# Folding the modulation accumulator inside the attention head loop: one full-width transpose through a different scratch buffer

A Trainium2 kernel in raw Bass, reviewed for correctness before it was run.

## The reference

~~~python
import math
import jax, jax.numpy as jnp
from jax import lax
import numpy as np
D_MODEL = 1024
BATCH = 1
SEQ = 512
DEPTH = 1
CHUNK = 64
Q_BLOCK = 128
PLE_DIM = 256
D_MIX = D_MODEL
D_ATTN = D_MIX // 2
D_CONV = D_MIX - D_ATTN
N_HEADS_A = 4
HEAD_DIM_V = D_ATTN // N_HEADS_A
HEAD_DIM_QK = HEAD_DIM_V // 2
CONV_WIDTH = 3
N_IN_PARTS = 8
D_IN = 4 * D_ATTN + 4 * D_CONV
EPS = 1e-6
SUBLN_EPS = 1e-5
def rms_norm(x, gain, eps=EPS):
    xf = x.astype(jnp.float32)
    y = xf * lax.rsqrt(jnp.mean(xf * xf, axis=-1, keepdims=True) + eps)
    return (y * gain.astype(jnp.float32)).astype(x.dtype)
def alibi_slopes(n_heads):
    return jnp.exp2(-8.0 * jnp.arange(1, n_heads + 1, dtype=jnp.float32) / n_heads)
def diff_attention(q, k, v, lam, slopes):
    seq = q.shape[1]
    scale = HEAD_DIM_QK ** -0.5
    outs = []
    for q0 in range(0, seq, Q_BLOCK):
        k_end = q0 + Q_BLOCK
        t = jnp.arange(q0, k_end)
        s = jnp.arange(k_end)
        scores = jnp.einsum('bqhmd,bkhmd->bhmqk', q[:, q0:k_end], k[:, :k_end]).astype(jnp.float32) * scale
        dist = jnp.abs(t[:, None] - s[None, :]).astype(jnp.float32)
        allowed = (s[None, :] // CHUNK) <= (t[:, None] // CHUNK)
        bias = jnp.where(allowed[None], -slopes[:, None, None] * dist[None], -jnp.inf)
        probs = jax.nn.softmax(scores + bias[None, :, None], axis=-1)
        weights = probs[:, :, 0] - lam * probs[:, :, 1]
        outs.append(jnp.einsum('bhqk,bkhd->bqhd', weights.astype(v.dtype), v[:, :k_end]))
    return jnp.concatenate(outs, axis=1)
def first_inputs(seed: int = 0) -> dict:
    key = jax.random.key(seed)
    ks = jax.random.split(key, 16)
    f32 = jnp.float32
    x = jax.random.normal(ks[0], (BATCH, SEQ, D_MODEL), f32)
    p = jax.random.normal(ks[1], (DEPTH, BATCH, SEQ, PLE_DIM), f32)
    pre_norm_gain = 1.0 + 0.02 * jax.random.normal(ks[2], (DEPTH, D_MODEL), f32)
    w_in = jax.random.normal(ks[3], (DEPTH, D_MODEL, D_IN), f32) * D_MODEL ** -0.5
    lambda_q1 = 0.1 * jax.random.normal(ks[4], (DEPTH, HEAD_DIM_QK), f32)
    lambda_k1 = 0.1 * jax.random.normal(ks[5], (DEPTH, HEAD_DIM_QK), f32)
    lambda_q2 = 0.1 * jax.random.normal(ks[6], (DEPTH, HEAD_DIM_QK), f32)
    lambda_k2 = 0.1 * jax.random.normal(ks[7], (DEPTH, HEAD_DIM_QK), f32)
    subln_gain = 1.0 + 0.02 * jax.random.normal(ks[8], (DEPTH, HEAD_DIM_V), f32)
    conv_w = jax.random.normal(ks[9], (DEPTH, CONV_WIDTH, D_CONV), f32) * CONV_WIDTH ** -0.5
    w_out = jax.random.normal(ks[10], (DEPTH, D_MIX, D_MODEL), f32) * D_MIX ** -0.5
    post_norm_gain = 1.0 + 0.02 * jax.random.normal(ks[11], (DEPTH, D_MODEL), f32)
    w_ple_proj = jax.random.normal(ks[12], (DEPTH, PLE_DIM, D_MODEL), f32) * PLE_DIM ** -0.5
    ple_norm_gain = 1.0 + 0.02 * jax.random.normal(ks[13], (DEPTH, D_MODEL), f32)
    w_ple_gate = jax.random.normal(ks[14], (DEPTH, D_MODEL, D_MODEL), f32) * D_MODEL ** -0.5
    return {"x": x, "p": p, "pre_norm_gain": pre_norm_gain, "w_in": w_in,
            "lambda_q1": lambda_q1, "lambda_k1": lambda_k1, "lambda_q2": lambda_q2,
            "lambda_k2": lambda_k2, "subln_gain": subln_gain, "conv_w": conv_w,
            "w_out": w_out, "post_norm_gain": post_norm_gain, "w_ple_proj": w_ple_proj,
            "ple_norm_gain": ple_norm_gain, "w_ple_gate": w_ple_gate}
def first_block(x, p, pre_norm_gain, w_in, lambda_q1, lambda_k1, lambda_q2, lambda_k2,
              subln_gain, conv_w, w_out, post_norm_gain, w_ple_proj, ple_norm_gain, w_ple_gate):
    bsz, seq, _ = x.shape
    slopes = alibi_slopes(N_HEADS_A)
    for i in range(DEPTH):
        lambda_init = 0.8 - 0.6 * math.exp(-0.3 * i)
        h = rms_norm(x, pre_norm_gain[i])
        proj = h @ w_in[i]
        q, k, v, z_a, b_gate, c_gate, u, z_c = jnp.split(proj, N_IN_PARTS, axis=-1)
        q = q.reshape(bsz, seq, N_HEADS_A, 2, HEAD_DIM_QK)
        k = k.reshape(bsz, seq, N_HEADS_A, 2, HEAD_DIM_QK)
        v = v.reshape(bsz, seq, N_HEADS_A, HEAD_DIM_V)
        lam = (jnp.exp(jnp.sum((lambda_q1[i] * lambda_k1[i]).astype(jnp.float32)))
               - jnp.exp(jnp.sum((lambda_q2[i] * lambda_k2[i]).astype(jnp.float32)))
               + lambda_init)
        attn = diff_attention(q, k, v, lam, slopes)
        attn = rms_norm(attn, subln_gain[i], SUBLN_EPS) * (1.0 - lambda_init)
        attn = attn.reshape(bsz, seq, D_ATTN) * jax.nn.silu(z_a)
        g = c_gate * u
        g_pad = jnp.pad(g, ((0, 0), (CONV_WIDTH - 1, 0), (0, 0)))
        conv = conv_w[i, 0] * g_pad[:, 0:seq]
        for j in range(1, CONV_WIDTH):
            conv = conv + conv_w[i, j] * g_pad[:, j:j + seq]
        conv_out = b_gate * conv * jax.nn.silu(z_c)
        mixed = jnp.concatenate([attn, conv_out], axis=-1) @ w_out[i]
        x = x + rms_norm(mixed, post_norm_gain[i])
        e = rms_norm(p[i] @ w_ple_proj[i], ple_norm_gain[i])
        x = x + jax.nn.sigmoid(x @ w_ple_gate[i]) * e
    return x
DEPTH_2 = 2
N_MIXERS = 2
FOURIER_GROUPS = 4
FOURIER_GROUP_DIM = D_MODEL // FOURIER_GROUPS
RET_HEADS = 4
RET_QK_DIM = D_MODEL // RET_HEADS
RET_V_DIM = 2 * RET_QK_DIM
RET_CHUNK = 128
ROPE_BASE = 10000.0
D_FF = -(-8 * D_MODEL // (3 * 256)) * 256
def rmsnorm(x, g):
    xf = x.astype(jnp.float32)
    y = xf * lax.rsqrt(jnp.mean(xf * xf, axis=-1, keepdims=True) + EPS)
    return (y * g.astype(jnp.float32)).astype(x.dtype)
def modulate(h, shift, scale):
    return h * (1.0 + scale[:, None, :]) + shift[:, None, :]
def fourier_mixer(h, w_o):
    B, S, D = h.shape
    hg = h.astype(jnp.float32).reshape(B, S, FOURIER_GROUPS, FOURIER_GROUP_DIM)
    f = jnp.fft.fftn(hg, axes=(1, 3), norm="ortho").real.astype(h.dtype)
    return f.reshape(B, S, D) @ w_o
def rotary(x, pos):
    half = x.shape[-1] // 2
    inv_freq = ROPE_BASE ** (-jnp.arange(half, dtype=jnp.float32) / half)
    ang = pos[:, None] * inv_freq[None, :]
    cos, sin = jnp.cos(ang), jnp.sin(ang)
    x1, x2 = x[..., :half], x[..., half:]
    return jnp.concatenate([x1 * cos - x2 * sin, x1 * sin + x2 * cos], axis=-1)
def chunk_retention(q, k, v, log_gamma, inclusive):
    B, H, S, dk = q.shape
    dv = v.shape[-1]
    C = RET_CHUNK
    N = S // C
    to_chunks = lambda a: jnp.moveaxis(a.reshape(B, H, N, C, a.shape[-1]), 2, 0)
    qc, kc, vc = to_chunks(q), to_chunks(k), to_chunks(v)
    t = jnp.arange(C)
    diff = t[:, None] - t[None, :]
    mask = (diff >= 0) if inclusive else (diff > 0)
    lg = log_gamma.astype(jnp.float32)[:, None, None]
    dmask = jnp.where(mask, jnp.exp(jnp.where(mask, diff, 0).astype(jnp.float32) * lg), 0.0)
    tf = t.astype(jnp.float32)[None, :, None]
    q_decay = jnp.exp((tf + 1.0) * lg)
    k_decay = jnp.exp((C - 1.0 - tf) * lg)
    chunk_decay = jnp.exp(C * lg)
    def step(R, xs):
        qb, kb, vb = xs
        scores = jnp.einsum('bhtd,bhsd->bhts', qb, kb) * dmask
        inner = jnp.einsum('bhts,bhsv->bhtv', scores, vb)
        cross = jnp.einsum('bhtd,bhdv->bhtv', qb, R) * q_decay
        R = R * chunk_decay + jnp.einsum('bhsd,bhsv->bhdv', kb * k_decay, vb)
        return R, inner + cross
    R0 = jnp.zeros((B, H, dk, dv), jnp.float32)
    _, out = lax.scan(step, R0, (qc, kc, vc))
    return jnp.moveaxis(out, 0, 2).reshape(B, H, S, dv)
def retention_mixer(h, w_in, w_out, log_g_fwd, log_g_bwd):
    B, S, _ = h.shape
    H, dk, dv = RET_HEADS, RET_QK_DIM, RET_V_DIM
    proj = h @ w_in
    q, k, v, g = jnp.split(proj, [H * dk, 2 * H * dk, 2 * H * dk + H * dv], axis=-1)
    heads = lambda a, d: a.astype(jnp.float32).reshape(B, S, H, d).transpose(0, 2, 1, 3)
    pos = jnp.arange(S, dtype=jnp.float32)
    q = rotary(heads(q, dk), pos)
    k = rotary(heads(k, dk), pos) * (dk ** -0.5)
    v = heads(v, dv)
    y_fwd = chunk_retention(q, k, v, log_g_fwd, True)
    flip = lambda a: jnp.flip(a, axis=2)
    y_bwd = flip(chunk_retention(flip(q), flip(k), flip(v), log_g_bwd, False))
    y = y_fwd + y_bwd
    mu = jnp.mean(y, axis=-1, keepdims=True)
    var = jnp.mean(jnp.square(y - mu), axis=-1, keepdims=True)
    y = (y - mu) * lax.rsqrt(var + EPS)
    y = y.transpose(0, 2, 1, 3).reshape(B, S, H * dv).astype(h.dtype)
    return (jax.nn.silu(g) * y) @ w_out
def swiglu(h, w_in, w_out):
    gate, up = jnp.split(h @ w_in, 2, axis=-1)
    return (jax.nn.silu(gate) * up) @ w_out
def second_inputs(seed: int = 0) -> dict:
    key = jax.random.key(seed)
    ks = jax.random.split(key, 14)
    D, F = D_MODEL, D_FF
    n_four = len(range(0, DEPTH_2, N_MIXERS))
    n_ret = len(range(1, DEPTH_2, N_MIXERS))
    ret_in_w = 2 * RET_HEADS * RET_QK_DIM + 2 * RET_HEADS * RET_V_DIM
    ret_v_w = RET_HEADS * RET_V_DIM
    nrm = lambda k, shape, s: jax.random.normal(k, shape, jnp.float32) * s
    return {
        "x": nrm(ks[0], (BATCH, SEQ, D), 1.0),
        "c": nrm(ks[1], (BATCH, D), 1.0),
        "w_ada": nrm(ks[2], (DEPTH_2, D, 6 * D), 0.5 * D ** -0.5),
        "b_ada": nrm(ks[3], (DEPTH_2, 6 * D), 0.01),
        "norm_mix_g": 1.0 + nrm(ks[4], (DEPTH_2, D), 0.02),
        "norm_ffn_g": 1.0 + nrm(ks[5], (DEPTH_2, D), 0.02),
        "w_fourier_out": nrm(ks[6], (n_four, D, D), D ** -0.5),
        "w_ret_in": nrm(ks[7], (n_ret, D, ret_in_w), D ** -0.5),
        "w_ret_out": nrm(ks[8], (n_ret, ret_v_w, D), ret_v_w ** -0.5),
        "w_ffn_in": nrm(ks[9], (DEPTH_2, D, 2 * F), D ** -0.5),
        "w_ffn_out": nrm(ks[10], (DEPTH_2, F, D), F ** -0.5),
        "final_norm_g": 1.0 + nrm(ks[11], (D,), 0.02),
        "w_ada_final": nrm(ks[12], (D, 2 * D), 0.5 * D ** -0.5),
        "b_ada_final": nrm(ks[13], (2 * D,), 0.01),
    }
def second_block(x, c, w_ada, b_ada, norm_mix_g, norm_ffn_g, w_fourier_out, w_ret_in, w_ret_out,
              w_ffn_in, w_ffn_out, final_norm_g, w_ada_final, b_ada_final):
    hidx = jnp.arange(RET_HEADS, dtype=jnp.float32)
    log_g_fwd = jnp.log1p(-jnp.exp2(-5.0 - hidx))
    log_g_bwd = jnp.flip(log_g_fwd)
    c_act = jax.nn.silu(c)
    for i in range(DEPTH_2):
        mod = c_act @ w_ada[i] + b_ada[i]
        sh1, sc1, g1, sh2, sc2, g2 = jnp.split(mod, 6, axis=-1)
        h = modulate(rmsnorm(x, norm_mix_g[i]), sh1, sc1)
        j = i // N_MIXERS
        if i % N_MIXERS == 0:
            m = fourier_mixer(h, w_fourier_out[j])
        else:
            m = retention_mixer(h, w_ret_in[j], w_ret_out[j], log_g_fwd, log_g_bwd)
        x = x + g1[:, None, :] * m
        h = modulate(rmsnorm(x, norm_ffn_g[i]), sh2, sc2)
        x = x + g2[:, None, :] * swiglu(h, w_ffn_in[i], w_ffn_out[i])
    shf, scf = jnp.split(c_act @ w_ada_final + b_ada_final, 2, axis=-1)
    return modulate(rmsnorm(x, final_norm_g), shf, scf)
def setup_inputs(seed=0):
    out = dict(first_inputs(seed))
    for name, value in second_inputs(seed + 1).items():
        if name != "x":
            out[name + "_2"] = value
    return out
def reference(
    x, p, pre_norm_gain, w_in, lambda_q1, lambda_k1, lambda_q2, lambda_k2, subln_gain, conv_w,
    w_out, post_norm_gain, w_ple_proj, ple_norm_gain, w_ple_gate, c_2, w_ada_2, b_ada_2,
    norm_mix_g_2, norm_ffn_g_2, w_fourier_out_2, w_ret_in_2, w_ret_out_2, w_ffn_in_2,
    w_ffn_out_2, final_norm_g_2, w_ada_final_2, b_ada_final_2,
):
    x = first_block(
        x, p, pre_norm_gain, w_in, lambda_q1, lambda_k1, lambda_q2, lambda_k2, subln_gain,
        conv_w, w_out, post_norm_gain, w_ple_proj, ple_norm_gain, w_ple_gate,
    )
    return second_block(
        x, c_2, w_ada_2, b_ada_2, norm_mix_g_2, norm_ffn_g_2, w_fourier_out_2, w_ret_in_2,
        w_ret_out_2, w_ffn_in_2, w_ffn_out_2, final_norm_g_2, w_ada_final_2, b_ada_final_2,
    )
_drawn_inputs = setup_inputs
def setup_inputs(seed=0):
    import zlib
    import numpy as np
    out = dict(_drawn_inputs(seed))
    spreads = {}
    factors = {'lambda_k1': 4.164,
     'lambda_q2': 4.39,
     'subln_gain': 6.354,
     'post_norm_gain': 4.275,
     'ple_norm_gain': 7.597,
     'b_ada_2': 5.312,
     'norm_mix_g_2': 44.333,
     'norm_ffn_g_2': 8.0,
     'final_norm_g_2': 8.049,
     'b_ada_final_2': 4.289}
    for name, (base, spread) in spreads.items():
        noise = np.random.default_rng([zlib.crc32(name.encode()), seed]).standard_normal(out[name].shape)
        drawn = base * np.exp(spread * noise) if base else spread * noise
        out[name] = __import__('jax').numpy.asarray(drawn.astype(out[name].dtype))
    for name, factor in factors.items():
        out[name] = (out[name] * factor).astype(out[name].dtype)
    return out
~~~

## The kernel before

This version failed with a data race:

~~~text
RaceCondition: Single-core race (core 0)
WRITE(scr) without proper synchronization with prior op READ(scr) which is DVE instruction #107, but this WRITE is only synchronized with DVE instructions through #106.
Prior Instruction I-2524 : DVE TensorReduce wait:S[dve_link]>=R[DVE_tmp_2521] out=[dt.float32@scr_set+7264:[[9216, 128], [1, 16]]] in=[dt.float32@scr_set+7680:[[9216, 128], [32, 16], [1, 32]]] op=AluOpType.add axis=AxisListType.X 
Current Instruction I-2525 : DVE StreamTranspose out=[dt.float32@scr_set+7680:[[9216, 128], [1, 512]]] in=[dt.float32@ada_acc_set+512:[[1024, 128], [1, 512]]]  update:S[dve_link]++1
~~~

Parts that the change does not touch are left out, as marked.

~~~python
import concourse.bass as bass
from concourse import mybir
from contextlib import ExitStack
P = 128
S = 512
D = 1024
KD = D // P
NH = 4
FF = 2816
FT = FF // P
NF = S // 2 + 2
HALF = (12, FT - 12)
TB = S // P
RING = 4
QUARTERS = 4
QW = 1024 // QUARTERS
LAM_INIT = 0.2
HT = S // 2
KH = 4
WARM = 11
SPLIT = {4: (6, 7), 5: (7,), 6: (4, 5, 6, 7), 7: (7,)}
SPLIT_AT = {4: 0, 5: 2, 6: 3, 7: 7}
MIDDLE = {4: 4, 5: 4, 6: 6, 7: 4}
N_ADA = 14
ADA_RING = 2
ADA_LAG = 6
COL = {}
NCOL = 0
# ... lines 29 to 42 left out
ATT_KS = (0, 1, 2, 4, 5, 6, 7, 3)
CH = {}
# ... lines 45 to 51 left out
N_CHUNK = _c
TI = {}
# ... lines 54 to 60 left out
BANK, TURN = [], []
# ... lines 62 to 75 left out
AUX = {}
# ... lines 77 to 95 left out
def build(nc, W, ADA, XT, PT, COLS, DIST, ROPE, DECAY, OUT):
    fp32, f32r = mybir.dt.float32, mybir.dt.float32r
    ALU, ACT, AX = mybir.AluOpType, mybir.ActivationFunctionType, mybir.AxisListType
    ctx = ExitStack()
    with ctx:
        def sb(name, shape, dt=fp32):
            return ctx.enter_context(nc.sbuf_tensor(name, shape, dt))
        def sem(name):
            return ctx.enter_context(nc.semaphore(name))
        w_raw = sb("w_raw", [P, RING, 1024])
        w_hi = sb("w_hi", [P, RING, 1024], f32r)
        w_lo = sb("w_lo", [P, RING, 1024], f32r)
        ada_raw = sb("ada_raw", [P, ADA_RING, 1024])
        ada_acc = sb("ada_acc", [P, 1024])
        X = sb("X", [P, KD, S])
        a_hi = sb("a_hi", [P, KD, S], f32r)
        a_lo = sb("a_lo", [P, KD, S], f32r)
        b_hi = sb("b_hi", [P, 12, S], f32r)
        b_lo = sb("b_lo", [P, 12, S], f32r)
        sq = sb("sq", [P, 2, S])
        sqsum = sb("sqsum", [P, S])
        rinv = sb("rinv", [P, S])
        tmp = sb("tmp", [P, 2, S])
        cols = sb("cols", [P, NCOL])
        ones_r = sb("ones_r", [P, P], f32r)
        ones = ones_r[:, :].bitcast(fp32)
        small = sb("small", [P, 72])
        mod = sb("mod", [P, N_ADA * KD])
        gs = sb("gs", [P, 5 * KD])
        rcol = sb("rcol", [P, TB])
        shift_hl = sb("shift_hl", [P, KD, 2], f32r)
        corr = sb("corr", [P, 2 * NH])
        scr = sb("scr", [P, 9216])
        banks = ctx.enter_context(nc.psum_tensor("banks", [P, 8, 512], fp32))
        aux = banks[:, 7, :]
        early_cols = slice(0, COL["b_ada"])
        other_cols = slice(COL["b_ada"], NCOL)
        ident = cols[:, COL["ident"]:COL["ident"] + P]
        fold, ada_part = ident[:, 0:32], ident[:, 32:64]
        zero, eps6, eps5, neglam, gsub = (small[:, n:n + 1] for n in range(5))
        lamv = small[:, 6:8]
        mx, nmx, rsum, rrec, c1 = (small[:, n:n + 2] for n in (8, 10, 12, 14, 16))
        lamp = small[:, 18:20]
        cact = small[:, 24:32]
        ctanh = small[:, 32:40]
        gple = small[:, 40:48]
        vsum, vmean = small[:, 51:55], small[:, 55:59]
        ada_col = small[:, 64:72]
        but0, minus_but0, flip = (small[:, n:n + 1] for n in (48, 49, 50))
        def area(n, k=1):
            v = scr[:, n * S:(n + k) * S]
            return v if k == 1 else v.rearrange("p (k s) -> p k s", k=k)
        Q, K, VB, ZA, dist, bias = (area(n) for n in range(6))
        SC = area(6, 4).rearrange("p (u m) s -> p u m s", m=2)
        WT = area(10, 2)
        CG = area(12)
        G = scr[:, 13 * S:14 * S + 2]
        lamt = scr[:, 15 * S:15 * S + 256]
        head_turned, head_fold, head_part = area(15), scr[:, 14 * S + 64:14 * S + 96], scr[:, 14 * S + 96:14 * S + 128]
        MIX, E = area(0, 8), area(8, 8)
        PV = scr[:, 16 * S:18 * S]
        XH, XL = b_hi, b_lo
        RPRE, RPRE2 = area(16), area(17)
        def normed_of(m, part):
            return tmp[:, m % 2, part] if part is FRONT else banks[:, 4 + m % 2, part]
        KQ = ada_raw[:, :, :].rearrange("p a (b s) -> p (a b) s", s=S)
        T2 = area(0, 2)
        SG = area(2, 2)
        HD = area(4, 2)
        TURNED = scr[:, 6 * S:8 * S]
        FM = area(0, 4)
        FU = area(4, 4)
        GG, Y = area(0, 4), area(4, 4)
        COS, SIN = area(8), area(9)
        DEC = scr[:, 10 * S:10 * S + 896]
        RT = area(12, 4)
        VR = area(16, 2)
        raw_in = [sem(f"raw_in{s}") for s in range(RING)]
        whi = sem("whi")
        wlo = sem("wlo")
        w_used = sem("w_used")
        ada_in = [sem(f"ada_in{s}") for s in range(ADA_RING)]
        ada_sum, ada_folded, head_folded = sem("ada_sum"), sem("ada_folded"), sem("head_folded")
        x_in = [sem(f"x_in{m}") for m in range(KD)]
        first_in, first_hi, rest_in = sem("first_in"), sem("first_hi"), sem("rest_in")
        cols_in, p_in, dist_in, rope_in, dec_in = (
            sem(n) for n in ("cols_in", "p_in", "dist_in", "rope_in", "dec_in"))
        const = sem("const")
        link_s = sem("dve_link")
        tile_ready, raw_ready, z_ready = sem("tile_ready"), sem("raw_ready"), sem("z_ready")
        pre_sum = sem("pre_sum")
        bank_read = [sem(f"bank_read{b}") for b in range(7)]
        aux_ready, aux_free = sem("aux_ready"), sem("aux_free")
        sq_ready, sq_added, r_ready = sem("sq_ready"), sem("sq_added"), sem("r_ready")
        res_done = sem("res_done")
        h_ready, h_hi, a_ready = sem("h_ready"), sem("h_hi"), sem("a_ready")
        lam_in, lam_e = sem("lam_in"), sem("lam_e")
        za_t, sc_ready, sc_read, nm_ready, ex_ready, w_ready = (
            sem(n) for n in ("za_t", "sc_ready", "sc_read", "nm_ready", "ex_ready", "w_ready"))
        v_hi, wt_hi, pv_ready, o_copied, o_sq, o_r, o_out, mix_hi, mix_ready = (
            sem(n) for n in ("v_hi", "wt_hi", "pv_ready", "o_copied", "o_sq", "o_r", "o_out", "mix_hi",
                             "mix_ready"))
        zc_t, cv_out = sem("zc_t"), sem("cv_out")
        y_sum, y_rest, sum_hi, sum_lo = (sem(n) for n in ("y_sum", "y_rest", "sum_hi", "sum_lo"))
        p_hi, p_ready = sem("p_hi"), sem("p_ready")
        x_new, xg_hi, xg_ready, e_ready = (sem(n) for n in ("x_new", "xg_hi", "xg_ready", "e_ready"))
        gt_s, xh, xl, shift_hi, shift_ready = (
            sem(n) for n in ("gt_s", "xh", "xl", "shift_hi", "shift_ready"))
        z_hi, f_edge, f_low, f_sum, f_hi, f_ready = (
            sem(n) for n in ("z_hi", "f_edge", "f_low", "f_sum", "f_hi", "f_ready"))
        half_ready, half_read, half_sq, half_sum, half_stats, half_ln, half_r = (
            sem(n) for n in ("half_ready", "half_read", "half_sq", "half_sum", "half_stats", "half_ln", "half_r"))
        half_h, half_hi, half_a, half_scaled, half_done, fin = (
            sem(n) for n in ("half_h", "half_hi", "half_a", "half_scaled", "half_done", "fin"))
# ... lines 210 to 223 left out
        NORMS = dict(pre=0, post=1, ple=2, four=3, ffn0=4, rnorm=5, ffn1=6, final=7)
# ... lines 225 to 228 left out
        FRONT, BACK = slice(0, HT), slice(HT, S)
# ... lines 230 to 239 left out
        def wait_raw(eng, at, t):
            eng.wait_ge(raw_ready, at("tile", t + 1))
        def read_out(ins, t):
            ins.then_inc(bank_read[BANK[t]], 1)
        def wait_read(eng, at, t):
            eng.wait_ge(bank_read[BANK[t]], at("bank", TURN[t] + 1))
# ... lines 246 to 335 left out
        def _(act):
# ... lines 337 to 449 left out
            def weights_hi(at, b):
                n = (b + 1) * P
                act.wait_ge(aux_ready, at("aux", AUX["body"] + 1 + b + 1))
                src = aux[:, 0:min(n, 3 * P)].rearrange("p (s q) -> p s q", q=P)
                ins = act.activation(query_block(b_hi, b), src, ACT.Copy)
                if b == 3:
                    ins = act.activation(key_rows(b_hi)[:, key_row(3)], aux[:, 3 * P:S], ACT.Copy)
                ins.then_inc(wt_hi, 1)
            with act.Fori(0, NH) as i:
                at = At(i, chunk=8, slot=32, tile=8, bank=2, aux=7, unit=4, one=1, two=2, eight=8)
# ... lines 460 to 463 left out
                act.wait_ge(z_ready, at("two", 1))
                act.activation(tmp[:, 1, :], banks[:, 3, :], ACT.Tanh, scale=0.5).then_inc(za_t, 1)
                exps(at, 1)
                act.wait_ge(aux_ready, at("aux", AUX["body"] + 1))
# ... lines 468 to 477 left out
                act.wait_ge(z_ready, at("two", 2))
                act.activation(tmp[:, 1, :], banks[:, 3, :], ACT.Tanh, scale=0.5).then_inc(zc_t, 1)
                act.wait_ge(pv_ready, at("one", 1))
                act.activation(sq[:, 0, :], banks[:, 4, :], ACT.Copy).then_inc(o_copied, 1)
                act.activation(sqsum[:, :], banks[:, 4, :], ACT.Square).then_inc(o_sq, 1)
                act.wait_ge(cv_out, at("one", 1))
                act.activation(b_hi[:, bass.ds(i + 4, 1), :].rearrange("p a s -> p (a s)"), tmp[:, 0, :], ACT.Copy,
                               scale=0.5).then_inc(mix_hi, 1)
                split_w(at, c0 + 11)
                rsqrt(AUX["body"] + 5, P, eps5, o_r, at)
                act.wait_ge(o_out, at("one", 1))
                act.activation(b_hi[:, bass.ds(i, 1), :].rearrange("p a s -> p (a s)"), tmp[:, 0, :],
                               ACT.Copy).then_inc(mix_hi, 1)
            act.dma_start(PV, PT).then_inc(p_in, 16)
# ... lines 492 to 541 left out
            def gate_post(m):
                act.wait_ge(x_new, KD + m + 1)
                dst = banks[:, BANK[t0 + m], :] if m else sqsum[:, :]
                act.activation(dst, X[:, m, :], ACT.Square).then_inc(sq_ready, 1)
                ins = act.activation(XH[:, m, :], X[:, m, :], ACT.Identity, bias=zero,
                                     scale=gs[:, KD + m:KD + m + 1])
                if m:
                    ins.then_inc(xh, 1)
                else:
                    read_out(ins, t0)
            for n in range(8):
                if n not in (3, 7):
# ... lines 554 to 578 left out
            for z in range(2 * NH):
                wait_tile(act, flat, t1 + z)
                for h in range(2):
                    half, tt = slice(2 * P * h, 2 * P * (h + 1)), 2 * (z % 2) + h
                    ins = act.activation(a_hi[:, z, half], banks[:, BANK[t1 + z], half], ACT.Identity, bias=zero,
                                         scale=rcol[:, tt:tt + 1])
                ins.then_inc(z_hi, 1)
                if z == 3:
                    act.wait_ge(aux_ready, AUX["fshift"] + 1)
# ... lines 588 to 659 left out
            swiglu(0, 5, TI["fout"])
            act.dma_start(scr[:, 8 * S:10 * S], ROPE).then_inc(rope_in, 16)
            split_norm(5, 2, AUX["rnorm"], TI["down0b"], vector(6), CH["ret"])
            def keys_queries(at, c, t):
# ... lines 664 to 672 left out
            def head(at, c, t):
# ... lines 674 to 692 left out
                for n in range(4):
                    act.wait_ge(pd, at("four", n + 1))
                    act.activation(b_hi[:, 8 + n, :], tmp[:, n % 2, :], ACT.Copy).then_inc(pd_hi, 1)
                split_w(at, c + 4)
                gate(1, t + 5)
# ... lines 698 to 718 left out
            RB = dict(chunk=16, slot=64, tile=28, bank=4, aux=1, four=4, three=3, one=1)
# ... lines 720 to 738 left out
            front_rsqrt(7)
            def finish(m, scaled, part, done):
                act.wait_ge(scaled, m + 1)
                act.activation(X[:, m, part], X[:, m, part], ACT.Identity, bias=vector(12)(m)).then_inc(done, 1)
            for m in range(2):
                finish(m, half_scaled, FRONT, half_done)
            back_square(7, t0, KD - 1)
            for m in range(2, 4):
                finish(m, half_scaled, FRONT, half_done)
            back_rsqrt(AUX["final"])
            for m in range(4, KD):
                finish(m, half_scaled, FRONT, half_done)
            for m in range(KD - 2):
                finish(m, x_scaled, BACK, x_done)
            act.wait_ge(x_done, KD - 2)
            act.dma_start(OUT[:, 5, BACK], X[:, 5, BACK]).then_inc(out_done, 16)
            act.wait_ge(fin, 2)
            act.dma_start(OUT[:, 7, BACK], X[:, 7, BACK]).then_inc(out_done, 16)
        @block.vector
        def _(dve):
            linked = [0]
            def link(ins, at=flat):
                linked[0] += 1
                ins.then_inc(link_s, 1)
                dve.wait_ge(link_s, at("link", linked[0]))
            steps = [0]
            def ada(at=flat, k=1):
                for _ in range(k):
                    a = steps[0]
                    steps[0] += 1
                    f = a % KD
                    dve.wait_ge(ada_in[a % ADA_RING], at("adaslot", 16 * (a // ADA_RING + 1)))
                    src = ada_raw[:, a % ADA_RING, :]
                    if f == 0:
                        ins = dve.tensor_scalar(ada_acc[:, :], src, cact[:, 0:1], None, ALU.mult)
                    else:
                        dve.wait_ge(ada_sum, at("ada", a))
                        ins = dve.scalar_tensor_tensor(out=ada_acc[:, :], in0=src, scalar=cact[:, f:f + 1],
                                                       in1=ada_acc[:, :], op0=ALU.mult, op1=ALU.add)
                    ins.then_inc(ada_sum, 1)
            def ada_out(u, g, at=flat):
                dve.wait_ge(aux_ready, at("aux", u + 1))
                if at.i is None:
                    dst, b = mod[:, KD * g:KD * g + KD], col("b_ada", KD * g, KD)
                else:
                    dst = mod[:, bass.ds(at("eight", KD * g), KD)]
                    b = cols[:, bass.ds(at("eight", COL["b_ada"] + KD * g), KD)]
                dve.tensor_tensor(dst, aux[:, 0:KD], b, ALU.add).then_inc(aux_free, 1)
            def ada_fold(g, at=flat):
                dve.wait_ge(ada_sum, at("ada", KD * (g + 1)))
                link(dve.transpose(TURNED, ada_acc[:, :]), at)
                dve.tensor_reduce(ada_part, TURNED.rearrange("p (j q) -> p j q", q=32), AX.X,
                                  ALU.add).then_inc(ada_folded, 1)
            def head_ada_fold(at):
                dve.wait_ge(ada_sum, at("ada", KD))
                for h in range(2):
                    link(dve.transpose(head_turned, ada_acc[:, h * S:(h + 1) * S]), at)
                    ins = dve.tensor_reduce(head_part[:, 16 * h:16 * h + 16],
                                            head_turned.rearrange("p (j q) -> p j q", q=32), AX.X, ALU.add)
                ins.then_inc(head_folded, 1)
            def add_square(v, m):
                if m < 1:
                    return
                dve.wait_ge(sq_ready, 8 * v + m + 1)
                if m >= 2:
                    dve.wait_ge(sq_added, added(v) + m - 1)
                dve.tensor_tensor(sqsum[:, :], sqsum[:, :], sq[:, m % 2, :], ALU.add).then_inc(sq_added, 1)
            def front_tile_made(v, m, g):
                dve.wait_ge(half_ready, SPLIT_AT[v] + SPLIT[v].index(m) + 1)
                dve.scalar_tensor_tensor(out=X[:, m, FRONT], in0=front_of(v, m),
                                         scalar=mod[:, KD * g + m:KD * g + m + 1], in1=X[:, m, FRONT],
                                         op0=ALU.mult, op1=ALU.add).then_inc(half_read, 1)
            def back_tile_made(v, t0, m, g):
                wait_tile(dve, flat, t0 + m)
                dve.scalar_tensor_tensor(out=X[:, m, BACK], in0=back_of(t0 + m),
                                         scalar=mod[:, KD * g + m:KD * g + m + 1], in1=X[:, m, BACK],
                                         op0=ALU.mult, op1=ALU.add).then_inc(res_done, 1)
            def add_full(v, t0, m):
                dve.wait_ge(sq_ready, 8 * v + m + 1)
                wait_read(dve, flat, t0 + m - 1)
                read_out(dve.tensor_tensor(sqsum[:, :], sqsum[:, :], banks[:, BANK[t0 + m], :], ALU.add), t0 + m)
            def add_front(v, t0, m):
                n = SPLIT_AT[v] + SPLIT[v].index(m) + 1
                dve.wait_ge(half_sq, n)
                if m == SPLIT[v][0]:
                    wait_read(dve, flat, t0 + m - 1)
                else:
                    dve.wait_ge(half_sum, n - 1)
                dve.tensor_tensor(sqsum[:, FRONT], sqsum[:, FRONT], front_of(v, m), ALU.add).then_inc(half_sum, 1)
            def add_back(v, t0, m):
                dve.wait_ge(sq_ready, 8 * v + m + 1)
                wait_read(dve, flat, t0 + m - 1)
                read_out(dve.tensor_tensor(sqsum[:, BACK], sqsum[:, BACK], back_of(t0 + m), ALU.add), t0 + m)
            def front_end(v, t0, g):
                if v != 6:
                    add_full(v, t0, SPLIT[v][0] - 1)
                for m in SPLIT[v]:
                    front_tile_made(v, m, g)
                    if (v, m) == (6, SPLIT[6][0]):
                        add_full(v, t0, m - 1)
                    add_front(v, t0, m)
            def split_norm(name, v, a, shift, t0, g, gain_of):
                low, full = [half_h, half_hi, half_a], [h_ready, h_hi, a_ready]
                def mult(m, part):
                    base = KH * (a - 1) if part is FRONT else 8 * a
                    up, _, done = low if part is FRONT else full
                    if m >= 2:
                        dve.wait_ge(done, base + m - 1)
                    dve.scalar_tensor_tensor(out=normed_of(m, part), in0=X[:, m, part], scalar=gain_of(m),
                                             in1=rinv[:, part], op0=ALU.mult, op1=ALU.mult).then_inc(up, 1)
                def lo(m, part):
                    base = KH * (a - 1) if part is FRONT else 8 * a
                    _, hi, done = low if part is FRONT else full
                    dve.wait_ge(hi, base + m + 1)
# ... lines 853 to 901 left out
            def residual(at, t, m, g, kept=False):
                wait_tile(dve, at, t)
                ins = dve.scalar_tensor_tensor(out=X[:, m, :], in0=banks[:, BANK[t], :],
                                               scalar=mod[:, KD * g + m:KD * g + m + 1], in1=X[:, m, :],
                                               op0=ALU.mult, op1=ALU.add)
                if kept:
                    ins.then_inc(res_done, 1)
                else:
                    read_out(ins, t)
            def residuals(t0, ms, g, v):
                for m in ms:
# ... lines 913 to 917 left out
            dve.memset(eps5, 1e-5)
            link(dve.memset(tmp[:, 0, 0:P], 1.0))
            dve.tensor_scalar(ones_r[:, :], tmp[:, 0, 0:P], 1.0, None, ALU.mult).then_inc(const, 1)
            for v, row0, rest in ((but0, 0.0, 1.0), (minus_but0, 0.0, -1.0), (flip, 1.0, -1.0)):
                link(dve.memset(v, rest))
# ... lines 923 to 934 left out
            for m in range(KD):
# ... lines 936 to 938 left out
                if m == 3:
# ... lines 940 to 942 left out
                    link(dve.tensor_tensor(lt[:, 0:2, :], lc[:, 0:2, :], lc[:, 2:4, :], ALU.mult))
                    dve.tensor_reduce(lamp, lt[:, 0:2, :], AX.X, ALU.add).then_inc(lam_in, 1)
            add_raw_square(KD - 1, pre_sum)
            dve.wait_ge(lam_e, 1)
            link(dve.tensor_tensor(neglam, lamv[:, 1:2], lamv[:, 0:1], ALU.subtract))
            link(dve.tensor_scalar(neglam, neglam, -LAM_INIT, None, ALU.add))
            link(dve.tensor_scalar(gsub, col("subln"), 0.5 * (1.0 - LAM_INIT), None, ALU.mult))
            link(dve.tensor_scalar(gple, col("ple", 0, KD), 0.5, None, ALU.mult))
            link(dve.memset(G[:, 0:2], 0.0))
            link(dve.tensor_tensor(head_fold, ident[:, 0:32], ident[:, 32:64], ALU.add))
            for n in (2, 3):
                link(dve.tensor_tensor(head_fold, head_fold, ident[:, 32 * n:32 * n + 32], ALU.add))
            dve.wait_ge(r_ready, 1)
            link(dve.tensor_tensor(RPRE2, RPRE, RPRE, ALU.mult))
            dve.wait_ge(lam_e, 2)
            link(dve.tensor_scalar(ctanh, ctanh, 1.0, 0.5, ALU.add, ALU.mult))
            link(dve.tensor_tensor(cact, ctanh, col("c", 0, KD), ALU.mult))
            dve.wait_ge(dist_in, 16)
            t0 = TI["body"]
            A0 = AUX["body"]
            def softmax_a(at, b):
                n = (b + 1) * P
                dve.wait_ge(sc_ready, at("unit", b + 1))
                for m in range(2):
                    dve.scalar_tensor_tensor(out=SC[:, b % 2, m, 0:n], in0=banks[:, 5 + m, 0:n], scalar=0.125,
                                             in1=bias[:, 3 * P - P * b:S], op0=ALU.mult,
                                             op1=ALU.add).then_inc(sc_read, 1)
                dve.wait_ge(sc_read, at("eight", 2 * b + 2))
                link(dve.tensor_reduce(mx, SC[:, b % 2, :, 0:n], AX.X, ALU.max), at)
                dve.tensor_scalar(nmx, mx, -1.0, None, ALU.mult).then_inc(nm_ready, 1)
            def softmax_b(at, b):
                n = (b + 1) * P
                dve.wait_ge(ex_ready, at("eight", 2 * b + 2))
                link(dve.reciprocal(rrec, rsum), at)
                link(dve.tensor_scalar(c1[:, 0:1], rrec[:, 1:2], neglam, None, ALU.mult), at)
                if b >= 2:
                    dve.wait_ge(aux_ready, at("aux", A0 + 1 + b - 2 + 1))
                link(dve.tensor_scalar(WT[:, b % 2, 0:n], SC[:, b % 2, 0, 0:n], rrec[:, 0:1], None, ALU.mult), at)
                dve.scalar_tensor_tensor(out=WT[:, b % 2, 0:n], in0=SC[:, b % 2, 1, 0:n], scalar=c1[:, 0:1],
                                         in1=WT[:, b % 2, 0:n], op0=ALU.mult, op1=ALU.add).then_inc(w_ready, 1)
            def weights_lo(at, b):
                n = (b + 1) * P
                dve.wait_ge(wt_hi, at("unit", b + 1))
                src = aux[:, 0:min(n, 3 * P)].rearrange("p (s q) -> p s q", q=P)
                ins = dve.tensor_tensor(query_block(b_lo, b), src, query_block(b_hi, b).bitcast(fp32), ALU.subtract)
                if b == 3:
                    last = key_row(3)
                    ins = dve.tensor_tensor(key_rows(b_lo)[:, last], aux[:, 3 * P:S],
                                            key_rows(b_hi)[:, last].bitcast(fp32), ALU.subtract)
                ins.then_inc(aux_free, 1)
            def evacuate(at, n, dst, by):
                wait_raw(dve, at, t0 + n)
                read_out(dve.tensor_tensor(dst, banks[:, BANK[t0 + n], :], by, ALU.mult), t0 + n)
            def scale_gate(at, n):
                wait_raw(dve, at, t0 + n)
                bank = banks[:, BANK[t0 + n], :]
                dve.tensor_tensor(bank, bank, RPRE, ALU.mult).then_inc(z_ready, 1)
            base = linked[0]
            per_link = 1 + 4 * 4 + 4 + 1 + 2
            with dve.Fori(0, NH) as i:
                at = At(i, chunk=8, tile=8, bank=2, aux=7, unit=4, one=1, two=2, eight=8, link=per_link,
                        ada=8, adaslot=64)
                evacuate(at, 0, Q, RPRE)
                evacuate(at, 1, K, RPRE)
                link(dve.tensor_scalar(bias, dist, cols[:, bass.ds(i + COL["slope"], 1)], None, ALU.mult), at)
                softmax_a(at, 0)
                evacuate(at, 2, VB, RPRE)
                softmax_b(at, 0)
                scale_gate(at, 3)
                softmax_a(at, 1)
                dve.wait_ge(za_t, at("one", 1))
                read_out(dve.scalar_tensor_tensor(out=ZA, in0=tmp[:, 1, :], scalar=1.0, in1=banks[:, 3, :],
                                                  op0=ALU.add, op1=ALU.mult), 3)
                ada(at, 1)
                dve.wait_ge(v_hi, at("one", 1))
                dve.tensor_tensor(b_lo[:, 8, :], aux, b_hi[:, 8, :].bitcast(fp32), ALU.subtract).then_inc(aux_free, 1)
                softmax_b(at, 1)
                softmax_a(at, 2)
                evacuate(at, 4, VB, RPRE)
                weights_lo(at, 0)
                softmax_b(at, 2)
                ada(at, 1)
                softmax_a(at, 3)
                evacuate(at, 5, CG, RPRE2)
                weights_lo(at, 1)
                ada(at, 1)
                softmax_b(at, 3)
                wait_raw(dve, at, t0 + 6)
                wait_read(dve, at, t0 + 5)
                read_out(dve.tensor_tensor(G[:, 2:2 + S], banks[:, 2, :], CG, ALU.mult), t0 + 6)
                wait_read(dve, at, t0 + 6)
                tap = [cols[:, bass.ds(i * 3 + (COL["conv"] + j), 1)] for j in range(3)]
                link(dve.tensor_scalar(tmp[:, 0, :], G[:, 0:S], tap[0], None, ALU.mult), at)
                for j in (1, 2):
                    link(dve.scalar_tensor_tensor(out=tmp[:, 0, :], in0=G[:, j:j + S], scalar=tap[j],
                                                  in1=tmp[:, 0, :], op0=ALU.mult, op1=ALU.add), at)
                    if j == 1:
                        weights_lo(at, 2)
                wait_read(dve, at, t0 + 4)
                link(dve.tensor_tensor(tmp[:, 0, :], tmp[:, 0, :], VB, ALU.mult), at)
                weights_lo(at, 3)
                ada(at, 1)
                scale_gate(at, 7)
                ada(at, 1)
                dve.wait_ge(zc_t, at("one", 1))
                read_out(dve.scalar_tensor_tensor(out=sq[:, 1, :], in0=tmp[:, 1, :], scalar=1.0, in1=banks[:, 3, :],
                                                  op0=ALU.add, op1=ALU.mult), t0 + 7)
                wait_read(dve, at, t0 + 7)
                dve.tensor_tensor(tmp[:, 0, :], tmp[:, 0, :], sq[:, 1, :], ALU.mult).then_inc(cv_out, 1)
                ada(at, 1)
                dve.wait_ge(mix_hi, at("two", 1))
                dve.wait_ge(cv_out, at("one", 1))
                dve.scalar_tensor_tensor(out=b_lo[:, bass.ds(i + 4, 1), :].rearrange("p a s -> p (a s)"),
                                         in0=tmp[:, 0, :], scalar=0.5,
                                         in1=b_hi[:, bass.ds(i + 4, 1), :].rearrange("p a s -> p (a s)").bitcast(fp32),
                                         op0=ALU.mult, op1=ALU.subtract).then_inc(mix_ready, 1)
# ... lines 1059 to 1061 left out
                dve.wait_ge(mix_ready, at("two", 1))
                link(dve.tensor_tensor(tmp[:, 0, :], sq[:, 0, :], rinv[:, :], ALU.mult), at)
                dve.scalar_tensor_tensor(out=tmp[:, 0, :], in0=tmp[:, 0, :], scalar=gsub, in1=ZA,
                                         op0=ALU.mult, op1=ALU.mult).then_inc(o_out, 1)
                dve.wait_ge(mix_hi, at("two", 2))
                dve.wait_ge(o_out, at("one", 1))
                dve.tensor_tensor(b_lo[:, bass.ds(i, 1), :].rearrange("p a s -> p (a s)"), tmp[:, 0, :],
                                  b_hi[:, bass.ds(i, 1), :].rearrange("p a s -> p (a s)").bitcast(fp32),
                                  ALU.subtract).then_inc(mix_ready, 1)
                head_ada_fold(at)
                ada_out(A0 + 6, 0, at)
            got = linked[0] - base
            assert got == per_link, got
            linked[0] = base + per_link * NH
            steps[0] = 8 * NH
            dve.wait_ge(p_hi, 1)
# ... lines 1078 to 1094 left out
            for m in range(KD):
                wait_read(dve, flat, t0 + m)
                link(dve.tensor_tensor(tmp[:, m % 2, :], MIX[:, m, :], rinv[:, :], ALU.mult))
                dve.scalar_tensor_tensor(out=X[:, m, :], in0=tmp[:, m % 2, :], scalar=col("post", m), in1=X[:, m, :],
                                         op0=ALU.mult, op1=ALU.add).then_inc(x_new, 1)
                if m:
# ... lines 1101 to 1149 left out
            for z in range(2 * NH):
                dve.wait_ge(z_hi, z + 1)
                for h in range(2):
                    half, tt = slice(2 * P * h, 2 * P * (h + 1)), 2 * (z % 2) + h
                    ins = dve.scalar_tensor_tensor(out=a_lo[:, z, half], in0=banks[:, BANK[td + z], half],
                                                   scalar=rcol[:, tt:tt + 1], in1=a_hi[:, z, half].bitcast(fp32),
                                                   op0=ALU.mult, op1=ALU.subtract)
                read_out(ins, td + z)
            dve.wait_ge(aux_ready, AUX["fshift"] + 1)
            first, edge = (aux[:, 2 * NH * n:2 * NH * (n + 1)].rearrange("p (g n) -> p g n", n=2) for n in range(2))
            link(dve.tensor_reduce(corr[:, 0:NH], first, AX.X, ALU.add))
            link(dve.tensor_copy(corr[:, NH:2 * NH], corr[:, 0:NH]))
            dve.tensor_reduce(corr[0:1, NH:2 * NH], edge[0:1], AX.X, ALU.add).then_inc(aux_free, 1)
            dve.wait_ge(aux_free, AUX["fshift"] + 1)
            t0 = TI["dft2"]
# ... lines 1165 to 1169 left out
            for g in range(NH):
                tz, tc = t0 + 2 * g, t0 + 2 * g + 1
                zs, flipped, cs = FU[:, 2 * (g % 2), :], FU[:, 2 * (g % 2) + 1, :], banks[:, BANK[tc], :]
                A, B = FM[:, 2 * (g % 2), :], FM[:, 2 * (g % 2) + 1, :]
# ... lines 1174 to 1178 left out
                dve.scalar_tensor_tensor(out=A[:, low], in0=zs[:, low], scalar=minus_but0, in1=cs[:, low],
                                         op0=ALU.mult, op1=ALU.add).then_inc(f_low, 1)
                ins = dve.scalar_tensor_tensor(out=A[:, mirrored], in0=zs[:, back], scalar=but0, in1=cs[:, back],
                                               op0=ALU.mult, op1=ALU.add)
                if g == NH - 1:
                    ins.then_inc(aux_free, 1)
                dve.wait_ge(f_low, 2 * g + 1)
                dve.tensor_tensor(A[:, 0:1], A[:, 0:1], corr[:, g:g + 1], ALU.add).then_inc(f_sum, 1)
# ... lines 1187 to 1317 left out
            def head(at, t):
# ... lines 1319 to 1331 left out
                def score_lo(n):
                    dve.wait_ge(pd_hi, at("four", n + 1))
                    read_out(dve.tensor_tensor(b_lo[:, 8 + n, :], tmp[:, n % 2, :], b_hi[:, 8 + n, :].bitcast(fp32),
                                               ALU.subtract), t + 1 + n)
                for n in range(4):
                    wait_tile(dve, at, t + 1 + n)
                    if n >= 2:
                        wait_read(dve, at, t + 1 + n - 2)
                    dve.tensor_tensor(tmp[:, n % 2, :], banks[:, BANK[t + 1 + n], :],
                                      DEC[:, 3 * P - P * n:3 * P - P * n + S], ALU.mult).then_inc(pd, 1)
                    if n:
# ... lines 1343 to 1386 left out
            PER = dict(tile=28, bank=4, aux=1, four=4, three=3, one=1, sixteen=16)
            first, t0 = TI["ret"], TI["retbody"]
            rotate(flat, first)
            head(flat, first + 4)
            per_link = 4 + 4
            base = linked[0]
            with dve.Fori(0, NH - 1) as i:
                at = Head(i, link=per_link, **PER)
                rotate(at, t0)
                for m in range(KD):
                    residual(at, t0 + 4 + m, m, 8)
                head(at, t0 + 12)
            assert linked[0] - base == per_link, linked[0] - base
            linked[0] = base + per_link * (NH - 1)
            t0 = TI["retout"]
            scale_columns(4, col("ffn", KD, KD), 10)
# ... lines 1403 to 1426 left out
        def _(pe):
# ... lines 1428 to 1590 left out
            def ada_columns(at, u, g):
                pe.wait_ge(ada_sum, at("ada", KD * (g + 1)))
                pe.wait_ge(aux_free, at("aux", u))
                for f in range(KD):
                    mm = pe.matmul(aux[:, f:f + 1], ada_acc[:, f * P:(f + 1) * P], ones[:, 0:1], start=True, stop=True)
                mm.then_inc(aux_ready, 1)
            def ada_rows(at, u, g):
# ... lines 1598 to 1602 left out
            def head_ada_rows(at, u):
                pe.wait_ge(head_folded, at("one", 1))
                pe.wait_ge(aux_free, at("aux", u))
                for b in range(4):
                    mm = pe.matmul(aux[32 * b:32 * b + 32, 0:KD], head_fold, head_part[:, b:32:4], start=True, stop=True)
                mm.then_inc(aux_ready, 1)
            pe.wait_ge(const, 1)
# ... lines 1610 to 1916 left out
            PER = dict(chunk=16, tile=28, bank=4, aux=1, four=4, three=3, one=1)
# ... lines 1918 to 1994 left out
def kernel(**inputs):
# ... lines 1996 to 2020 left out
    data = dict(W=stream, ADA=np.ascontiguousarray(ada), XT=tokens(a["x"][0]), PT=tokens(a["p"][0, 0]),
                COLS=np.ascontiguousarray(cols), DIST=dist, ROPE=rope, DECAY=decay)
    nc = bacc.Bacc("TRN2", target_bir_lowering=False, num_devices=1)
    aps = {k: nc.dram_tensor(f"in_{k}", v.shape, mybir.dt.float32, kind="ExternalInput").ap() for k, v in data.items()}
    out = nc.dram_tensor("out", (P, KD, S), mybir.dt.float32, kind="ExternalOutput").ap()
# ... lines 2026 to 2030 left out
~~~

## The change

Each trip of the head loop ends by turning the 1024-wide modulation accumulator with a 32×32 block transpose and summing each block row, so that the TensorEngine can finish the product from 32 columns. The former code did this in two 512-wide halves through one scratch area, and nothing ordered the second transpose, which overwrites that scratch, after the first reduction's read of it. The new code borrows the two-slot `tmp` buffer, which is 1024 wide, so one transpose and one reduction do the work. The count of linked VectorE instructions per trip drops by one to match.

~~~diff
--- before.py
+++ after.py
@@ -150,9 +150,10 @@
         WT = area(10, 2)
         CG = area(12)
         G = scr[:, 13 * S:14 * S + 2]
         lamt = scr[:, 15 * S:15 * S + 256]
-        head_turned, head_fold, head_part = area(15), scr[:, 14 * S + 64:14 * S + 96], scr[:, 14 * S + 96:14 * S + 128]
+        head_turned = tmp[:, :, :].rearrange("p a s -> p (a s)")
+        head_fold, head_part = scr[:, 14 * S + 64:14 * S + 96], scr[:, 14 * S + 96:14 * S + 128]
         MIX, E = area(0, 8), area(8, 8)
         PV = scr[:, 16 * S:18 * S]
         XH, XL = b_hi, b_lo
         RPRE, RPRE2 = area(16), area(17)
@@ -790,12 +791,10 @@
                 dve.tensor_reduce(ada_part, TURNED.rearrange("p (j q) -> p j q", q=32), AX.X,
                                   ALU.add).then_inc(ada_folded, 1)
             def head_ada_fold(at):
                 dve.wait_ge(ada_sum, at("ada", KD))
-                for h in range(2):
-                    link(dve.transpose(head_turned, ada_acc[:, h * S:(h + 1) * S]), at)
-                    ins = dve.tensor_reduce(head_part[:, 16 * h:16 * h + 16],
-                                            head_turned.rearrange("p (j q) -> p j q", q=32), AX.X, ALU.add)
+                link(dve.transpose(head_turned, ada_acc[:, :]), at)
+                ins = dve.tensor_reduce(head_part, head_turned.rearrange("p (j q) -> p j q", q=32), AX.X, ALU.add)
                 ins.then_inc(head_folded, 1)
             def add_square(v, m):
                 if m < 1:
                     return
@@ -997,9 +996,9 @@
                 wait_raw(dve, at, t0 + n)
                 bank = banks[:, BANK[t0 + n], :]
                 dve.tensor_tensor(bank, bank, RPRE, ALU.mult).then_inc(z_ready, 1)
             base = linked[0]
-            per_link = 1 + 4 * 4 + 4 + 1 + 2
+            per_link = 1 + 4 * 4 + 4 + 1 + 1
             with dve.Fori(0, NH) as i:
                 at = At(i, chunk=8, tile=8, bank=2, aux=7, unit=4, one=1, two=2, eight=8, link=per_link,
                         ada=8, adaslot=64)
                 evacuate(at, 0, Q, RPRE)
~~~

## The check

The check is the build for the chip, then a run in the instruction-level simulator with its race detector on. The run must end, and the outputs must be finite and agree with the reference within bounds. The ways it can end:

A. it passes
B. a data race: two accesses to the same memory (SBUF, PSUM or DRAM) that nothing orders, a PSUM bank conflict among them
C. a semaphore race: a wait that different increments can meet, or an increment or clear that is not ordered with a wait and can change what the wait sees
D. deadlock or hang: instructions wait on each other for ever, whether the build finds the cycle, the simulator stops, or the run times out
E. NaN or inf turns up in an output or on the way
F. wrong values: finite, but they differ from the reference by more than the check allows
G. a read of memory that was never written or still holds another tile's data, or an access out of bounds
H. the build refuses the kernel: no space, an operand or instruction that the hardware rules do not allow, or a check of the builder such as low-precision accumulation
I. the chip stops the program with an error

## The review, before the run

**What the earlier failure shows.** The detector reported a write-after-read with both instructions on DVE: TensorReduce #107 read the scratch, and the next StreamTranspose was ordered only through #106. Program order on VectorE therefore does not order a later write after an earlier read. It takes a wait on a semaphore that covers the reader, or an explicit drain, between the two. Any new home for `head_turned` has to meet the same rule against its own earlier readers.

**`tmp`, least trusted.** `head_turned` now covers `tmp[:, 0, :]` and `tmp[:, 1, :]`. The end of a trip on DVE runs as follows:

1. `scalar_tensor_tensor(out=tmp[:, 0, :], ... in1=ZA ...).then_inc(o_out, 1)`.
2. `wait_ge(mix_hi, at("two", 2))` and `wait_ge(o_out, at("one", 1))`.
3. `tensor_tensor(b_lo[:, bass.ds(i, 1), :]..., tmp[:, 0, :], b_hi..., ALU.subtract).then_inc(mix_ready, 1)`, which reads `tmp[:, 0, :]`.
4. `head_ada_fold`: `wait_ge(ada_sum, at("ada", KD))`, then `link(dve.transpose(head_turned, ada_acc[:, :]), at)`, which writes all of `tmp`.

Step 3 signals `mix_ready`, whose second count of the trip DVE does not wait for before step 4. The only new wait is on `ada_sum`. Its eighth count comes from the last `ada` step, which is issued before step 1 (six calls are visible; the rest must lie in the omitted lines 1059–1061). The `o_out` wait covers DVE only through step 1. The `link` wait comes after the transpose and cannot protect it.

The transpose is thus ordered through the `o_out` instruction and not through the subtract that follows it. If the subtract is instruction N, the write at N+1 is ordered through N−1, the same pattern as #107 against #106.

The same trip shows the needed form. Before the earlier overwrite of `tmp[:, 0, :]`, the code has `dve.wait_ge(mix_ready, at("two", 1))`, which waits for DVE's own read by the `b_lo[i + 4]` subtract. A matching wait for `at("two", 2)` is absent. The Trainium skill's "VectorE: DVE Perf Modes" likewise says that the pipeline drain is no visibility fence between dependent VectorE instructions. The old area 15 had no such reader, so this hazard is new and is reached on the first trip.

**Other users of `tmp`, safe.**
- ScalarE's last read of `tmp[:, 0, :]` is the copy into `b_hi[i]`, covered by the `mix_hi` wait.
- DVE's last read of `tmp[:, 1, :]` writes `sq[:, 1, :]` and is covered by `wait_read(dve, at, t0 + 7)`.
- ScalarE's next tanh into `tmp[:, 1, :]` waits for `z_ready` from a later DVE instruction.
- The reduction's read is covered before the next trip: `ada_out` waits for `aux_ready`, and PE raises that only after `head_folded`.

**Transpose to reduce.** The transpose is linked, so the reduction sees finished data.

**`ada_acc`.** The next trip's first `tensor_scalar` overwrites it after the linked transpose.

**`head_part`.** PE waits for `head_folded`; DVE waits for `aux_ready` before the next trip rewrites it.

**Counts.** Links per trip are 1 for the bias, 4×(1+3) for softmax, 4 for the convolution, 1 for the output scaling and 1 for the fold, which makes 23. `per_link` is 1+16+4+1+1 = 23, so the assertion holds and the register targets agree. `head_folded` still rises once per trip.

**Shapes and values.** `tmp` flattens to 1024 contiguous columns. The reduction yields 32 columns, the same layout as the two 16-column halves. `ada_fold` already uses a 1024-wide transpose of this kind, so no new operand form appears. The summation per block is unchanged.

**Space.** No allocation is added.

The unordered overwrite of `tmp[:, 0, :]` by the transpose comes before any effect on the output could be compared.

A 4%, B 91%, C 1%, D 1%, E 0.5%, F 1%, G 0.5%, H 1%, I 0%

Forecast: B

## The result

The version failed with a data race.

~~~text
RaceCondition: Single-core race (core 0)
WRITE(tmp) without proper synchronization with prior op READ(tmp) which is DVE instruction #105, but this WRITE is only synchronized with DVE instructions through #104.
Prior Instruction I-2510 : DVE TensorTensor out=[dt.float32r@b_lo_set:R[DVE_tmp_2517][[6144, 128], [1, 512]]] in=[dt.float32@tmp_set:[[1024, 128], [1, 512]], dt.float32@b_hi_set:R[DVE_tmp_2515][[6144, 128], [1, 512]]] op=AluOpType.subtract  update:S[mix_ready]++1
Current Instruction I-2520 : DVE StreamTranspose wait:S[ada_sum]>=R[DVE_tmp_2374] out=[dt.float32@tmp_set:[[1024, 128], [1, 1024]]] in=[dt.float32@ada_acc_set:[[1024, 128], [1, 1024]]]  update:S[dve_link]++1
~~~

## The repair

A later version passed the same check. Against the failing version:

~~~diff
--- before.py
+++ after.py
@@ -786,18 +786,19 @@
                     b = cols[:, bass.ds(at("eight", COL["b_ada"] + KD * g), KD)]
                 dve.tensor_tensor(dst, aux[:, 0:KD], b, ALU.add).then_inc(aux_free, 1)
             def ada_fold(g, at=flat):
                 dve.wait_ge(ada_sum, at("ada", KD * (g + 1)))
                 link(dve.transpose(TURNED, ada_acc[:, :]), at)
                 dve.tensor_reduce(ada_part, TURNED.rearrange("p (j q) -> p j q", q=32), AX.X,
                                   ALU.add).then_inc(ada_folded, 1)
             def head_ada_fold(at):
                 dve.wait_ge(ada_sum, at("ada", KD))
+                dve.wait_ge(mix_ready, at("two", 2))
                 link(dve.transpose(head_turned, ada_acc[:, :]), at)
                 ins = dve.tensor_reduce(head_part, head_turned.rearrange("p (j q) -> p j q", q=32), AX.X, ALU.add)
                 ins.then_inc(head_folded, 1)
             def add_square(v, m):
                 if m < 1:
                     return
                 dve.wait_ge(sq_ready, 8 * v + m + 1)
                 if m >= 2:
                     dve.wait_ge(sq_added, added(v) + m - 1)
~~~

## Why

The fault is a write-after-read on `tmp[:, 0, :]`, with both instructions on the VectorEngine queue. The change made `head_turned = tmp[:, :, :].rearrange("p a s -> p (a s)")`. From then on, `link(dve.transpose(head_turned, ada_acc[:, :]), at)` writes all 1024 columns of `tmp`.

At the end of a trip of the head loop the order on that queue is this:

1. `scalar_tensor_tensor(out=tmp[:, 0, :], ...)` ends in `.then_inc(o_out, 1)`.
2. The queue waits for `mix_hi` at `at("two", 2)` and for `o_out` at `at("one", 1)`.
3. The subtract into `b_lo[:, bass.ds(i, 1), :]` reads `tmp[:, 0, :]` and ends in `.then_inc(mix_ready, 1)`.
4. `head_ada_fold` waits for `ada_sum` at `at("ada", KD)`, and the transpose overwrites `tmp`.

The `o_out` wait covers the queue through step 1. The `ada_sum` count is complete with the last accumulation step. Six `ada` calls are visible in the body, and all stand before step 1. The other two accumulation steps must stand in the left-out lines ahead of `dve.wait_ge(mix_ready, at("two", 1))`. So no wait between steps 3 and 4 covers step 3.

The message agrees. The reader is the TensorTensor that updates `mix_ready`, instruction #105. The writer is the StreamTranspose, whose only wait is on `ada_sum`, and it is synchronised through #104.

The numbers fit the earlier failure too. There the first transpose of the fold came straight after the same subtract. The reduce after it was #107, and the link wait covered through #106. That makes the first transpose #106 and the subtract #105, which leaves #104 for the `o_out` instruction.

The link does not help, because its wait comes after the transpose it is attached to. It orders the reduce behind the transpose, not the transpose behind the subtract.

The change did remove the earlier race: with one transpose and one reduce, nothing overwrites the scratch while that reduce reads it. It moved the destination onto a buffer that still had an unguarded reader on the same engine.

The repair is the single line `dve.wait_ge(mix_ready, at("two", 2))`, placed before the transpose. `mix_ready` rises twice per trip: once from the `b_lo[i + 4]` subtract and once from the `b_lo[i]` subtract. With `two=2`, the target on trip i is 2i+2, which is reached only when the second subtract has completed.

This is a cure and not a silencer: the transpose now waits for the completion of the very instruction that reads the bytes. It cannot block for ever on its own queue, since the subtract stands earlier in that queue. The body already uses the same form, with `at("two", 1)`, before its earlier overwrite of `tmp[:, 0, :]`.

The diff holds nothing else, and the repaired version passed. The new `per_link`, the full-width reduction and `head_part` therefore had no part in the fault. The cost in time of the extra wait is not shown.

## On a chip

Nothing shown settles whether a chip would go wrong here. The Trainium skill's "VectorE: DVE Perf Modes" measures stale read-after-write between consecutive VectorEngine instructions without a semaphore, but reports no case of one instruction's write overtaking an earlier instruction's read. If the transpose did land before the subtract had read its input, the code shows that `b_lo[i]` would be computed from turned `ada_acc` data, and the attention half of the mix would be wrong.

## The review in hindsight

The review was right. The deciding step was to list the last readers of the newly borrowed buffer and ask which wait covers each. It found that "Step 3 signals `mix_ready`, whose second count of the trip DVE does not wait for before step 4", and predicted ordering "through the `o_out` instruction and not through the subtract that follows it". The message shows exactly that gap, #105 against #104. The wait it called absent, `mix_ready` at `at("two", 2)`, is the line the repair adds.

One support is weaker than it reads. The cited skill page measures a later read that sees stale data, whereas this is a later write over an earlier read. The earlier detector message was the sounder ground, and the review had already used it.

## What to carry to other kernels

When a change moves a scratch view onto an existing buffer, list every last reader of that buffer, those on the same engine included, and find for each the wait that covers its completion. A wait on the instruction before the reader does not cover the reader, and a link whose wait follows the writer does not protect what the writer overwrites. Where a reader already increments a semaphore, check that the writer waits, before the overwrite, for the count that this reader's completion brings, as the passing version does, or for a count that is raised only after it, as `aux_ready` is after `head_folded`, or that an explicit drain stands between the two.
